# A change to a kernel

A Trainium2 kernel in raw Bass. Each change is traced through the code before it is run; then its result is given, and at the end why.

## The inputs

From the reference program:

~~~python
D_MODEL = 1024
BATCH = 1
SEQ = 1024
DEPTH = 1
DEC_BATCH = 8
DEC_SEQ = 8
PAST_LEN = 4096
PAGE_SIZE = 128
HEAD_DIM = 64
MIX_W = D_MODEL
H_A = 8
H_B = 4
H_C = 4
A_W = H_A * HEAD_DIM
B_W = H_B * HEAD_DIM
C_W = H_C * HEAD_DIM
DECAY_LORA = 32
AAA_LORA = 32
GATE_LORA = 96
A_SPLIT = (A_W, A_W, A_W, DECAY_LORA, AAA_LORA, GATE_LORA)
A_COLS = sum(A_SPLIT)
B_SPLIT = (B_W, B_W, B_W)
B_COLS = sum(B_SPLIT)
IDX_HEADS = 8
IDX_DIM = 64
C_SPLIT = (C_W, C_W, C_W, IDX_HEADS * IDX_DIM, IDX_DIM, IDX_HEADS)
C_COLS = sum(C_SPLIT)
W_IN = A_COLS + B_COLS + C_COLS
DIL_GROUPS = ((128, 1), (512, 4), (2048, 16))
WINDOW = max(w for w, _ in DIL_GROUPS)
TOPK_MAX = 256
Q_BLOCK = 128
N_BUCKETS = 32
REL_MAX_DIST = 4096
N_ATT_HEADS = H_B + H_C
D_FF = -(-(8 * D_MODEL) // (3 * 256)) * 256
PLE_DIM = 256
RMS_EPS = 1e-6
LN_EPS = 1e-5
GN_EPS = 64e-5
STATE_NAMES = ('a_wkv', 'a_shift', 'b_k', 'b_v', 'c_k', 'c_v', 'c_idx')
kernel_name = 'hymba_rwkv7_dilated_dsa_step'
~~~

The reference program's inputs, by name, type and shape:

~~~text
x_prompt: float32 [1, 1024, 1024]
x_sample: float32 [8, 8, 1024]
state_a_wkv: float32 [8, 1, 8, 64, 64]
state_a_shift: float32 [8, 1, 1696]
cache_b_k: float32 [8, 1, 2048, 4, 64]
cache_b_v: float32 [8, 1, 2048, 4, 64]
cache_c_k: float32 [320, 1, 128, 4, 64]
cache_c_v: float32 [320, 1, 128, 4, 64]
cache_c_idx: float32 [320, 1, 128, 64]
page_table: int32 [8, 32]
p_prompt: float32 [1, 1, 1024, 256]
p_sample: float32 [1, 8, 8, 256]
g_mix: float32 [1, 1024]
w_in: float32 [1, 1024, 3816]
mu_a: float32 [1, 1696]
w0_a: float32 [1, 512]
w2_a: float32 [1, 32, 512]
a0_a: float32 [1, 512]
a2_a: float32 [1, 32, 512]
g2_a: float32 [1, 96, 512]
kk_a: float32 [1, 512]
ka_a: float32 [1, 512]
rk_a: float32 [1, 8, 64]
lnx_g: float32 [1, 512]
lnx_b: float32 [1, 512]
idx_ln_g: float32 [1, 64]
idx_ln_b: float32 [1, 64]
rel_bias: float32 [32, 8]
w_out: float32 [1, 1024, 1024]
g_ffn: float32 [1, 1024]
w_gate: float32 [1, 1024, 2816]
w_up: float32 [1, 1024, 2816]
w_down: float32 [1, 2816, 1024]
g_ple: float32 [1, 1024]
w_ple_gate: float32 [1, 1024, 1024]
w_ple_proj: float32 [1, 256, 1024]
g_final: float32 [1024]
~~~

## The kernel

This version passes the check below. Parts that the changes do not touch are left out, as marked.

~~~python
from contextlib import ExitStack
import numpy as np
import concourse.bass as bass
from concourse import mybir
F32 = mybir.dt.float32
BF16 = mybir.dt.bfloat16
I32 = mybir.dt.int32
ALU = mybir.AluOpType
ACT = mybir.ActivationFunctionType
AX = mybir.AxisListType
P = 128
D_MODEL = 1024
SEQ = 1024
N_SEQ, DEC = 8, 8
# ... lines 15 to 17 left out
A_W, B_W, C_W = 512, 256, 256
# ... lines 19 to 22 left out
COL_QX = COL_C + 3 * C_W
# ... lines 24 to 28 left out
PAST = 4096
# ... lines 30 to 32 left out
KSEL = 256
NEG = -1e30
TAKEN = -3e38
PCH = 8
CHW = W_IN // PCH
def phase_input(nc, D):
    QT = SEQ // P
# ... lines 40 to 44 left out
        sb = lambda n, s, dt=F32: ctx.enter_context(nc.sbuf_tensor("i_" + n, s, dt))
        ps = lambda n, s: ctx.enter_context(nc.psum_tensor("i_" + n, s, F32))
        sem = lambda n: nc.alloc_semaphore("i_" + n)
# ... lines 48 to 52 left out
        ident = sb("ident", [P, P])
# ... lines 54 to 57 left out
        half = sb("half", [P, 1])
# ... lines 59 to 73 left out
        unsel = sb("unsel", [P, SEQ], BF16)
# ... lines 75 to 78 left out
        consts = sem("consts")
# ... lines 80 to 93 left out
        half_at = sem("half")
# ... lines 95 to 97 left out
        own_at = sem("own")
        unsel_at = sem("unsel")
        unsel_out = sem("unsel_out")
        score_out = sem("score_out")
        stored = [sem(f"stored{c}") for c in range(PCH)]
# ... lines 103 to 222 left out
                def own(ins):
                    own_n[0] += 1
                    ins.then_inc(own_at, 1)
                    dve.wait_ge(own_at, own_n[0])
# ... lines 227 to 260 left out
                def select(i, rounds):
                    L = P * (i + 1)
                    for r in rounds:
                        src = work if r else score
                        own(nc.vector.max(top8[:, :], src[:, 0:L]))
                        own(nc.vector.match_replace(work[:, 0:L], top8[:, :], src[:, 0:L], TAKEN))
# ... lines 267 to 344 left out
def phase_mlp(nc, D):
# ... lines 346 to 348 left out
    DC, DW = 4, D_MODEL // 4
    LAST = TILES - 1
    rows_of = lambda t: P if t < LAST else LIVE - LAST * P
    with ExitStack() as ctx:
        sb = lambda n, s, dt=F32: ctx.enter_context(nc.sbuf_tensor("m_" + n, s, dt))
        sem = lambda n: nc.alloc_semaphore("m_" + n)
# ... lines 355 to 364 left out
        ident = sb("ident", [P, P])
        gffn = sb("gffn", [P, KO])
        gple = sb("gple", [P, KO])
        half = sb("half", [P, 1])
# ... lines 369 to 421 left out
        units = [(0, t) for t in range(LAST)] + [(0, LAST)] + [(1, t) for t in range(LAST)] \
# ... lines 423 to 425 left out
        DBANKS = 5
# ... lines 427 to 557 left out
                def finish(t):
                    r = rows_of(t)
                    for b in range(2):
                        act.wait_ge(done, 2 * t + b + 1)
                        if t:
                            act.wait_ge(gated, 2 * t)
                        src = B[0:r, b, :] if t < LAST or b == 0 else B[64:P, b, :]
                        nc.scalar.activation(gate[0:r, 512 * b:512 * b + 512], src, ACT.Sigmoid).then_inc(sig_at, 1)
                    if t == LAST:
                        act.wait_ge(pp_done, 2 * t + 2)
                        nc.scalar.activation(ppx[0:64, :], B[64:P, 3, :], ACT.Copy).then_inc(ppx_at, 1)
                    act.wait_ge(summed, 2 * t + 2)
                    if t:
                        act.wait_ge(ms2_at, t)
                    act.wait_ge(squared, N1 + min(t + 2, N4))
                    nc.scalar.activation(junk[0:r, :], hres[0:r, t, :], ACT.Square, accum_out=ss2[0:r, :])\
                        .then_inc(squared2, 1)
# ... lines 575 to 867 left out
H_A = 8
# ... lines 869 to 877 left out
        self.eng, self.sem, self.n = eng, sem, 0
# ... lines 879 to 884 left out
        sb = lambda n, s, dt=F32: ctx.enter_context(nc.sbuf_tensor("a_" + n, s, dt))
# ... lines 886 to 888 left out
        self.last, self.unsel = sb("last", [P, SEQ]), sb("unsel", [P, SEQ], BF16)
# ... lines 890 to 893 left out
        self.S = {n: nc.alloc_semaphore("a_" + n) for n in names}
        self.nc, self.D = nc, D
    def load_first(self, sp):
        D, S = self.D, self.S
# ... lines 898 to 904 left out
        for dst, name in ((self.w2x, "w2x"), (self.a2x, "a2x"), (self.g2, "g2_a")):
# ... lines 906 to 908 left out
        nc, S = self.nc, self.S
# ... lines 910 to 924 left out
    chunks = lambda j: 1 if j == 0 else 2
# ... lines 926 to 931 left out
        sb = lambda n, s: ctx.enter_context(nc.sbuf_tensor("a_" + n, s, F32))
        ps = lambda n, s: ctx.enter_context(nc.psum_tensor("a_" + n, s, F32))
        sem = lambda n: nc.alloc_semaphore("a_" + n)
# ... lines 935 to 940 left out
        ident, low0, low0T, own = at("ident"), at("low0"), at("low0T"), at("own")
# ... lines 942 to 945 left out
        half = sb("half", [P, H_A])
# ... lines 947 to 949 left out
        kk, kksq, k2, ka, pv, rv, bv, qv = (sb(n, [P, A_W]) for n in ("kk", "kksq", "k2", "ka", "pv", "rv", "bv", "qv"))
# ... lines 951 to 961 left out
        N = sb("N", [P, 2, 2, A_W])
# ... lines 963 to 975 left out
        S = {n: sem(n) for n in (
            "st_in n_in v_in d dmu m lora loraT lT z sig cum exps kk sq ssk "
            "rsk kkn k2 p r b q rk bonus pown own owned bq pr evacB evacP mat mats LT1 L xt0 low vb lnb Wdone W Udone U Sdone "
            "Ydone yev ST yc ysq var rstd out stored cached stT stTe Zdone zev VUx Sxdone Sfin soT souT sout souted wkv "
            "const").split()}
# ... lines 981 to 1027 left out
                def store(j):
                    R, t0 = rows_of(j), row_at(j)
                    sp.wait_ge(S["out"], j + 1)
                    sp.dma_start(D["ymix"][t0:t0 + R, 0:A_W], out[0:R, :]).then_inc(S["stored"], 16)
# ... lines 1032 to 1470 left out
                def select(n):
                    for _, k in zip(range(n), rounds):
                        mix_.round_of(dve, k)
# ... lines 1474 to 1822 left out
def phase_mix(nc, D):
# ... lines 1824 to 1827 left out
FAR = PAST + DEC - 1
TCH, TCW = 9, 471
NT = TCH * TCW
SPAN = SEQ + P - 1
S_TOT = PAST + DEC
# ... lines 1833 to 1847 stand in the diff
    def bit(self, own, b):
        v, lo, hi = self.nc.vector, slice(0, 64), slice(64, P)
        cut = self.cut[:, :].bitcast(F32)
# ... lines 1851 to 1861 stand in the diff
            own(v.tensor_scalar(self.over[:, :], self.score[:, :], cut, None, ALU.is_gt, ALU.add,
                                accum_out=self.count[:, :]))
            own(v.tensor_copy(self.upper[:, :], self.count[hi, :]))
            own(v.tensor_scalar(self.upper[:, :], self.count[lo, :], self.upper[:, 0:1], None, ALU.add))
            own(v.tensor_scalar(self.room[lo, :], self.upper[:, :], -1.0, float(KSEL), ALU.mult, ALU.add))
        elif k == 1:
            own(v.tensor_scalar(self.same[:, :], self.score[:, :], cut, None, ALU.is_equal))
        elif k == 2:
            own(v.tensor_tensor_scan(self.rank[:, :], self.same[:, :], self.same[:, :], 0.0, ALU.add, ALU.max))
            own(v.tensor_tensor(self.upper[:, :], self.room[lo, :], self.rank[lo, self.width - 1:self.width], ALU.subtract))
            own(v.tensor_copy(self.room[hi, :], self.upper[:, :]))
        elif k == 3:
            own(v.scalar_tensor_tensor(self.same[:, :], self.rank[:, :], self.room[:, 0:1], self.same[:, :], ALU.is_le,
# ... lines 1875 to 1941 stand in the diff
                    sp.dma_start(bias[:, h, :], src).then_inc(table_in[h], 16)
                sp.dma_start(ident[:, :], D["ident"]).then_inc(S["consts"], 16)
                def load(i):
                    for kind, col in ((0, COL_B), (1, COL_C)):
# ... lines 1946 to 1949 left out
                sp.dma_start(kth.score[0:64, 0:S_HALF], D["s_score"][:, 0:S_HALF]).then_inc(s_score_in, 16)
                sp.dma_start(kth.score[64:P, :], D["s_score"][:, S_HALF:S_TOT]).then_inc(s_score_in, 16)
                for kind, col in ((0, COL_B + 2 * B_W), (1, COL_C + 2 * C_W)):
                    sp.dma_start(V[:, :, kind, :],
# ... lines 1954 to 2016 stand in the diff
                def own(ins):
# ... lines 2018 to 2131 stand in the diff
                        pe.wait_ge(table_in[h], 16)
# ... lines 2133 to 2139 stand in the diff
                    turn_rows(0, g)
# ... lines 2141 to 2156 stand in the diff
    CH = 2 * NCH
    KEYS = J * P
    TOT = KEYS + DEC
    COL = COL_C if sparse else COL_B
    KS, VS = 8, 12
    TURN_BANKS = (0, 1, 3, 4)
    LOGIT_BANKS = (2, 7)
    with ExitStack() as ctx:
        sb = lambda n, s, dt=F32: ctx.enter_context(nc.sbuf_tensor(f"{tag}_" + n, s, dt))
        sem = lambda n: nc.alloc_semaphore(f"{tag}_" + n)
        ident = sb("ident", [P, P])
# ... lines 2168 to 2173 left out
        bias = sb("bias", [P, TOT])
        logit = sb("logit", [P, 2, TOT])
# ... lines 2176 to 2178 left out
        PT = sb("PT", [P, 2, 4, P])
        PTn = sb("PTn", [DEC, P])
        mx = sb("mx", [P, 2, NCH + 1])
        nmx = sb("nmx", [P, 2])
        den = sb("den", [P, 2])
        rden = sb("rden", [P, 2])
# ... lines 2185 to 2188 left out
        turned, turned_out = sem("turned"), sem("turned_out")
        if sparse:
            spread = sb("spread", [P, 2, P])
            spreadb = sb("spreadb", [P, 2, P], BF16)
            unsel = sb("unsel", [P, TOT], BF16)
            pages = sb("pages", [P, N_SEQ], I32)
            part = sb("part", [P, 1])
            idx4 = sb("idx4", [P, N_SEQ], I32)
# ... lines 2197 to 2202 stand in the diff
        keysT_out = [sem(f"keysT_out{i}") for i in range(2)]
        K_in = [sem(f"K_in{n}") for n in range(KS)]
        V_in = [sem(f"V_in{n}") for n in range(VS)]
        def source(name, g, c, n):
            return D[name][4 * g + n].rearrange("(p j) w -> p j w", j=J)[:, 4 * c:4 * c + 4, :]
        with nc.Block() as block:
# ... lines 2209 to 2214 left out
            def load_small(eng):
                eng.dma_start(ident[:, :], D["ident"]).then_inc(new_in, 16)
                eng.dma_start(new[:, :], D["proj"][SEQ:SEQ + 64, COL:COL + B_COLS]).then_inc(new_in, 16)
                if sparse:
                    eng.dma_start(spread[:, :, :], D["spread"]).then_inc(spread_in, 16)
                    for k in range(2):
                        eng.dma_start(unsel[64 * k:64 * k + 64, :], D["s_unsel"]).then_inc(unsel_in, 16)
# ... lines 2222 to 2242 left out
                def values(numbers):
                    for k in numbers:
                        if k >= VS:
                            eng.wait_ge(S["pv"], (k - VS) // 4 + 1)
                        piece_dma(eng, "c_v" if sparse else "b_v", k, Vp[:, k % VS, :], V_in[k % VS])
# ... lines 2248 to 2252 left out
            def _(sp):
# ... lines 2254 to 2261 left out
                c0 = A_W + (B_W if sparse else 0)
                sp.dma_start(D["ymix"][SEQ + 64:ROWS, c0:c0 + B_W], D["x"][SEQ + 64:ROWS, 0:B_W])\
                    .then_inc(pad_stored, 16)
                for g in range(2):
                    sp.wait_ge(S["out"], g + 1)
                    r0 = SEQ + 32 * g
                    sp.dma_start(D["ymix"][r0:r0 + 32, c0:c0 + B_W], out[:, :]).then_inc(S["stored"], 16)
                sp.wait_ge(S["stored"], 32)
                sp.wait_ge(pad_stored, 16)
            @block.gpsimd
            def _(pool):
                nc.gpsimd.memset(Qb[:, :, :, :], 0.0).then_inc(zeroed, 1)
# ... lines 2274 to 2279 stand in the diff
                    load_small(act)
                    load_bias(act)
                    load_late(act)
# ... lines 2283 to 2289 left out
                def softmax(g):
                    act.wait_ge(S["nmx"], g + 1)
                    nc.scalar.activation(logit[:, g, :], logit[:, g, :], ACT.Exp, bias=nmx[:, g:g + 1],
                                         accum_out=den[:, g:g + 1]).then_inc(S["prob"], 1)
# ... lines 2294 to 2299 left out
                for k in range(CH):
                    act.wait_ge(S["probT"], k + 1)
                    if k >= 2:
                        act.wait_ge(S["pv"], k - 1)
                    nc.scalar.activation(PT[:, k % 2, :, :],
                                         B[:, TURN_BANKS[k % 4], :].rearrange("p (j q) -> p j q", j=4),
                                         ACT.Copy).then_inc(S["PT"], 1)
            @block.vector
            def _(dve):
                own_n = [0]
                def own(ins):
# ... lines 2311 to 2316 stand in the diff
                    if ch >= 2:
                        dve.wait_ge(S["products"], ch - 1)
                    nc.vector.tensor_copy(KpT[:, ch % 2, n, i, :], B[:, TURN_BANKS[b % 4], :])\
                        .then_inc(keysT_out[i], 1)
                def logits(g, c):
                    last, s = c == NCH, g * (NCH + 1) + c
                    cols = slice(KEYS, TOT) if last else slice(512 * c, 512 * c + 512)
                    b = bias[:, cols] if last else \
                        bias[:, 0:KEYS].rearrange("q (p j) -> q j p", j=J)[:, 4 * c:4 * c + 4, :]
                    w = DEC if last else 512
                    src, dst = B[:, LOGIT_BANKS[s % 2], 0:w], logit[:, g, cols]
                    if not last:
                        src, dst = (x.rearrange("q (j p) -> q j p", j=4) for x in (src, dst))
                    if last:
                        dve.wait_ge(S["newT"], g + 1)
                    else:
                        dve.wait_ge(S["products"], g * NCH + c + 1)
                    nc.vector.tensor_tensor_reduce(out=dst, in0=src, in1=b, scale=1.0, scalar=-3e38, op0=ALU.add,
                                                   op1=ALU.max, accum_out=mx[:, g, c:c + 1]).then_inc(S["logit"], 1)
# ... lines 2336 to 2340 left out
                def finish(g):
                    dve.wait_ge(S["prob"], g + 1)
                    own(nc.vector.reciprocal(rden[:, g:g + 1], den[:, g:g + 1]))
                    dve.wait_ge(S["PTn"], g + 1)
                    nc.vector.tensor_copy(PTn[:, :], B[0:DEC, 5, 0:P]).then_inc(S["rden"], 1)
                    dve.wait_ge(S["out_new"], g + 1)
                    if g == 0:
                        dve.wait_ge(masks_in, 32)
                    nc.vector.scalar_tensor_tensor(on[:, :], B[:, 6, 0:B_W], rden[:, g:g + 1], hmask[:, :], ALU.mult,
                                                   ALU.mult).then_inc(S["on"], 1)
                    dve.wait_ge(S["picked"], g + 1)
                    if g:
                        dve.wait_ge(S["stored"], 16)
                    nc.vector.tensor_copy(out[:, :], B[0:32, 5, 0:B_W]).then_inc(S["out"], 1)
# ... lines 2355 to 2366 left out
                for pair in range(2):
                    for k in range(2):
                        rows = slice(64 * k, 64 * k + 64)
                        h = 2 * pair + k
                        nc.vector.tensor_scalar(
                            Qb[rows, pair, :, 8 * h:8 * h + 8],
                            B[rows, 5, 64 * pair:64 * pair + 64].rearrange("p (n t) -> p n t", n=N_SEQ), 0.125, None,
                            ALU.mult).then_inc(turned_out, 1)
                    nc.vector.tensor_copy(KnT[:, pair, :], B[:, 5, P + 64 * pair:P + 64 * pair + 64])\
                        .then_inc(turned_out, 1)
                for ch in range(CH):
# ... lines 2378 to 2380 left out
                    if ch == 0:
                        dve.wait_ge(S["bias_in"], 16 * 4 * DEC)
                    if ch:
                        logits((ch - 1) // NCH, (ch - 1) % NCH)
# ... lines 2385 to 2390 stand in the diff
                finish(0)
                finish(1)
            @block.tensor
            def _(pe):
                mm_ = lambda o, l, r, s=True, e=True: nc.tensor.matmul(o, l, r, start=s, stop=e)
                tp = nc.tensor.transpose
# ... lines 2397 to 2451 left out
                def turn_probs(k):
                    g, c = k // NCH, k % NCH
                    if k >= 4:
                        pe.wait_ge(S["PT"], k - 3)
                    if c == 0:
                        pe.wait_ge(S["prob"], g + 1)
                    for j in range(4):
                        mm = tp(B[:, TURN_BANKS[k % 4], P * j:P * j + P], logit[:, g, 512 * c + P * j:512 * c + P * j + P],
                                ident[:, :])
                    mm.then_inc(S["probT"], 1)
# ... lines 2462 to 2491 left out
def phase_index_c(nc, D, mix_):
    J = PAST // P
    NQ = 4
    STEPS = NQ * N_SEQ
    TOT = PAST + DEC
    with ExitStack() as ctx:
        sb = lambda n, s, dt=F32: ctx.enter_context(nc.sbuf_tensor("x_" + n, s, dt))
        sem = lambda n: nc.alloc_semaphore("x_" + n)
# ... lines 2500 to 2504 left out
        table_out, stored = mix_.S["table_out"], mix_.S["score_out"]
        ident = sb("ident", [P, P])
# ... lines 2507 to 2527 left out
        with nc.Block() as block:
# ... lines 2529 to 2611 left out
            def _(pe):
# ... lines 2613 to 2644 left out
                for s in range(STEPS):
# ... lines 2646 to 2650 left out
                    mm_(B[:, 2 + s % 2, :], qd[:, s % N_SEQ, :], kxT[:, s % 2, :]).then_inc(products, 1)
# ... lines 2652 to 2657 left out
                pe.wait_ge(relun_at, 1)
                for n in range(N_SEQ):
# ... lines 2660 to 2667 stand in the diff
           "last_score": (P, SEQ), "s_score": (64, S_TOT)}
# ... lines 2669 to 2676 stand in the diff
    block = i[:, None] // 64 == i[None, :] // 64
    low = (i[:, None] < i[None, :]) & block
# ... lines 2679 to 2710 left out
    sparse = np.where(dist >= 0, 0.0, NEG)
# ... lines 2712 to 2762 left out
def program(nc, D, phases=None):
# ... lines 2764 to 2771 left out
    D = {n: nc.dram_tensor(n, a.shape, mybir.dt.from_np(a.dtype), kind="ExternalInput").ap()
         for n, a in arrays.items()}
    for n, shape in SCRATCH.items():
        D[n] = nc.dram_tensor(n, shape, F32, kind="Internal").ap()
    for n, shape in SCRATCH_BF16.items():
        D[n] = nc.dram_tensor(n, shape, BF16, kind="Internal").ap()
    for n, shape in OUTPUTS.items():
        D[n] = nc.dram_tensor(n, shape, F32, kind="ExternalOutput").ap()
# ... lines 2780 to 2796 left out
~~~

## The check

Each version is built for the chip and then run in the instruction-level simulator with its race detector on. The run must end, and the outputs must be finite and agree with the reference within bounds. A version can fail by a data race, a semaphore race, a deadlock, NaN or inf, wrong values, a read of memory that it has not written, or a refusal by the build. The simulator fills memory that was never written with NaN and refuses most reads of bytes that still belong to an earlier tile.

## Change 1, to the kernel above

~~~diff
--- before.py
+++ after.py
@@ -1833,15 +1833,24 @@
 S_HALF = PAST // 2
 S_BITS = 32
 S_STEPS = S_BITS + 5
+S_EARLY = 22
 class Kth:
     def __init__(self, nc, sb, tag, width):
         self.nc, self.width = nc, width
         self.score, self.same = sb(tag + "score", [P, width]), sb(tag + "same", [P, width])
         self.rank = sb(tag + "rank", [P, width])
         self.over = sb(tag + "over", [P, width], BF16)
-        self.cut, self.step = sb(tag + "cut", [P, 1], I32), sb(tag + "step", [64, 1], I32)
+        self.cut, self.move = sb(tag + "cut", [P, 1], I32), sb(tag + "move", [64, 1], I32)
         self.count, self.upper = sb(tag + "count", [P, 1]), sb(tag + "upper", [64, 1])
         self.room = sb(tag + "room", [P, 1])
+        self.unsel, self.fresh = sb(tag + "unsel", [P, S_HALF], BF16), sb(tag + "fresh", [P, DEC], BF16)
+    def step(self, own, k):
+        if k == 0:
+            self.start(own)
+        if k < S_BITS:
+            self.bit(own, S_BITS - 1 - k)
+        else:
+            self.finish(own, k - S_BITS)
     def start(self, own):
         own(self.nc.vector.memset(self.cut[:, :], 0))
         own(self.nc.vector.memset(self.score[0:64, S_HALF:self.width], -3.4028234e38))
@@ -1851,11 +1860,11 @@
         own(v.tensor_scalar(self.over[:, :], self.score[:, :], cut, None, ALU.is_ge, ALU.add, accum_out=self.count[:, :]))
         own(v.tensor_copy(self.upper[:, :], self.count[hi, :]))
         own(v.tensor_scalar(self.upper[:, :], self.count[lo, :], self.upper[:, 0:1], KSEL - 0.5, ALU.add, ALU.is_lt))
-        own(v.tensor_scalar(self.step[:, :], self.upper[:, :], float(2 ** b) if b < 31 else -1.0, None, ALU.mult))
-        own(v.scalar_tensor_tensor(self.cut[lo, :], self.step[:, :], 2 ** (b - 1) if b else 0, self.cut[lo, :],
+        own(v.tensor_scalar(self.move[:, :], self.upper[:, :], float(2 ** b) if b < 31 else -1.0, None, ALU.mult))
+        own(v.scalar_tensor_tensor(self.cut[lo, :], self.move[:, :], 2 ** (b - 1) if b else 0, self.cut[lo, :],
                                    ALU.bitwise_xor, ALU.bitwise_xor))
         own(v.tensor_scalar(self.cut[hi, :], self.cut[lo, :], 0, None, ALU.bitwise_xor))
-    def finish(self, own, k, unsel, fresh):
+    def finish(self, own, k):
         v, lo, hi = self.nc.vector, slice(0, 64), slice(64, P)
         cut = self.cut[:, :].bitcast(F32)
         if k == 0:
@@ -1875,67 +1884,69 @@
                                        ALU.mult))
             own(v.tensor_tensor(self.same[:, :], self.same[:, :], self.over[:, :], ALU.add))
         else:
-            own(v.tensor_scalar(unsel, self.same[:, 0:S_HALF].rearrange("q (p j) -> q j p", j=PAST // P), 0.5, NEG,
+            own(v.tensor_scalar(self.unsel[:, :].rearrange("q (j p) -> q j p", p=64),
+                                self.same[:, 0:S_HALF].rearrange("q (p j) -> q j p", j=PAST // P), 0.5, NEG,
                                 ALU.is_lt, ALU.mult))
-            own(v.tensor_scalar(fresh, self.same[hi, S_HALF:self.width], 0.5, NEG, ALU.is_lt, ALU.mult))
-def phase_prompt(nc, D):
+            own(v.tensor_scalar(self.fresh[hi, :], self.same[hi, S_HALF:self.width], 0.5, NEG, ALU.is_lt, ALU.mult))
+def phase_prompt(nc, D, kth):
     QT = SEQ // P
     FIRST = KSEL // P
     LAST = QT - 1
-    units = [(i, kind, h) for i in range(QT) for kind in range(2) for h in range(4)]
-    N = len(units)
+    pairs = [(i, kind, r) for i in range(QT) for kind in range(2) for r in range(2)]
+    M = len(pairs)
+    NG = 4
+    ROWS_AT = ((0, 1), (2,), (3,), ())
     with ExitStack() as ctx:
         sb = lambda n, s, dt=F32: ctx.enter_context(nc.sbuf_tensor("p_" + n, s, dt))
         ps = lambda n, s: ctx.enter_context(nc.psum_tensor("p_" + n, s, F32))
         sem = lambda n: nc.alloc_semaphore("p_" + n)
         ident = sb("ident", [P, P])
         identb = sb("identb", [P, P], BF16)
+        flip = sb("flip", [P, P])
         bias = sb("bias", [P, 8, SPAN])
         rows = sb("rows", [P, 2, 2, 2 * B_W])
-        KT = sb("KT", [64, 8, SEQ])
+        KT = sb("KT", [P, 4, SEQ])
         V = sb("V", [P, QT, 2, B_W])
-        QTt = sb("QTt", [64, 2, 8, P])
-        logit = sb("logit", [P, 2, SEQ])
-        prob = sb("prob", [P, 2, SEQ])
-        PT = sb("PT", [P, 2, QT, P])
+        QTt = sb("QTt", [P, 2, 4, P])
+        prob = sb("prob", [P, 2, 2, SEQ])
+        PT = sb("PT", [P, 2, 2, QT, P])
         unsel = sb("unsel", [P, 2, SEQ], BF16)
-        kth = Kth(nc, sb, "s_", S_HALF + DEC)
-        s_unsel = sb("s_unsel", [P, S_HALF], BF16)
-        s_fresh = sb("s_fresh", [P, DEC], BF16)
-        mx = sb("mx", [P, 2])
-        nmx = sb("nmx", [P, 2])
-        den = sb("den", [P, 2, 4])
-        rden = sb("rden", [P, 2, 4])
+        mx = sb("mx", [P, 2, 2])
+        nmx = sb("nmx", [P, 2, 2])
+        den = sb("den", [P, 4, 4])
+        rden = sb("rden", [P, 4, 4])
+        outT = sb("outT", [P, 2, P])
         out = sb("out", [P, 2, B_W])
         psS = ps("psS", [P, 2, 1024])
         psP = ps("psP", [P, 2, 512])
-        psO = ps("psO", [P, 2, 512])
+        psO = ps("psO", [P, 2, P])
+        psR = ps("psR", [P, 2, P])
         S = {n: sem(n) for n in (
-            "consts identb turned_out logits logit nmx prob PT pv rden out own s_steps probT_bank").split()}
+            "consts identb rowsT rows_out logits logit nmx prob probT PT pv outT rden own").split()}
         rows_in = [sem(f"rows_in{u}") for u in range(2)]
         unsel_in = [sem(f"unsel_in{u}") for u in range(2)]
-        V_in = sem("V_in")
-        s_score_in, s_unsel_out = sem("s_score_in"), sem("s_unsel_out")
-        turns = sem("turns")
+        V_in, s_score_in, flip_in, flipped = (sem(n) for n in ("V_in", "s_score_in", "flip_in", "flipped"))
         stored = [sem(f"stored{u}") for u in range(2)]
-        NG = 4
-        probT_no, banks = {}, 0
-        for n, (i, _, _) in enumerate(units):
-            for b in range(i // 4 + 1):
-                probT_no[n, b] = banks
-                banks += 1
-        flip = prob[:, 0, 0:P]
-        chunks = [(h, c0, min(512, SPAN - c0)) for h in range(8) for c0 in range(0, SPAN, 512)]
-        flip_in, flipped = sem("flip_in"), sem("flipped")
         table_in = [sem(f"table_in{h}") for h in range(8)]
         flipped_out = [sem(f"flipped_out{e}") for e in range(2)]
+        probT_no, outs_no, banks = {}, {}, 0
+        for m, (i, _, _) in enumerate(pairs):
+            if m >= 3 and m % 2:
+                outs_no[m // 2 - 1] = banks
+                banks += 1
+            for u in range(2):
+                for b in range(i // 4 + 1):
+                    probT_no[m, u, b] = banks
+                    banks += 1
+        outs_no[M // 2 - 1] = banks
+        chunks = [(h, c0, min(512, SPAN - c0)) for h in range(8) for c0 in range(0, SPAN, 512)]
         def flipped_chunk(m):
             h, c0, w = chunks[m]
             return psS[:, m % 4 // 2, m % 2 * 512:m % 2 * 512 + w], bias[:, h, c0:c0 + w]
         with nc.Block() as block:
             @block.sync
             def _(sp):
-                sp.dma_start(flip, D["flip"]).then_inc(flip_in, 16)
+                sp.dma_start(flip[:, :], D["flip"]).then_inc(flip_in, 16)
                 for h in range(8):
                     t = D["table"][h, FAR - SEQ - P + 2:FAR - SEQ - P + 3]
                     src = bass.AP(t.tensor, t.offset, [[1, P], [1, SPAN]])
@@ -1954,63 +1965,85 @@
                                  D["proj"][0:SEQ, col:col + B_W].rearrange("(i p) n -> p i n", p=P)).then_inc(V_in, 16)
                 for i in range(QT):
                     if i >= FIRST:
-                        sp.wait_ge(S["logits"], 8 * (i - 1))
+                        sp.wait_ge(S["logits"], 4 * (i - 1))
                         sp.dma_start(unsel[:, i % 2, 0:(i + 1) * P], D["unsel"][i * P:(i + 1) * P, 0:(i + 1) * P])\
                             .then_inc(unsel_in[i % 2], 16)
                     if i + 2 < QT:
-                        sp.wait_ge(turns, NG * (i + 1))
+                        sp.wait_ge(S["rowsT"], NG * (i + 1))
                         load(i + 2)
-                    if i == LAST:
-                        sp.wait_ge(S["s_steps"], 1)
-                        to = D["s_unsel"][:, 0:PAST].rearrange("q (j h p) -> h q j p", h=2, p=64)
-                        for half in range(2):
-                            sp.dma_start(to[half], s_unsel[64 * half:64 * half + 64, :].rearrange("q (j p) -> q j p", p=64))\
-                                .then_inc(s_unsel_out, 16)
-                        sp.dma_start(D["s_unsel"][:, PAST:S_TOT], s_fresh[64:P, :]).then_inc(s_unsel_out, 16)
                     for kind in range(2):
-                        n = 2 * i + kind
-                        sp.wait_ge(S["out"], n + 1)
+                        sp.wait_ge(S["PT"], outs_no[2 * i + kind] + 1)
                         sp.dma_start(D["ymix"][i * P:(i + 1) * P, A_W + kind * B_W:A_W + (kind + 1) * B_W],
                                      out[:, kind, :]).then_inc(stored[kind], 16)
                 for kind in range(2):
                     sp.wait_ge(stored[kind], 16 * QT)
-                sp.wait_ge(s_unsel_out, 48)
             @block.scalar
             def _(act):
-                def turned_rows(i, g):
-                    act.wait_ge(turns, NG * i + g + 1)
-                    src = psO[0:64, 1, :].rearrange("p (h t) -> p h t", h=4)
-                    kind = g // 2
-                    if g % 2 == 0:
-                        ins = nc.scalar.activation(QTt[:, i % 2, 4 * kind:4 * kind + 4, :], src, ACT.Copy, scale=0.125)
+                def rows_evac(i, g):
+                    kind, key = g // 2, g % 2
+                    act.wait_ge(S["rowsT"], NG * i + g + 1)
+                    if key:
+                        ins = nc.scalar.activation(KT[:, 2 * kind:2 * kind + 2, i * P:(i + 1) * P], psR[:, :, :], ACT.Copy)
                     else:
-                        ins = nc.scalar.activation(KT[:, 4 * kind:4 * kind + 4, i * P:(i + 1) * P], src, ACT.Copy)
-                    ins.then_inc(S["turned_out"], 1)
+                        ins = nc.scalar.activation(QTt[:, i % 2, 2 * kind:2 * kind + 2, :], psR[:, :, :], ACT.Copy,
+                                                   scale=0.125)
+                    ins.then_inc(S["rows_out"], 1)
+                def exponent(m, u):
+                    i, kind, r = pairs[m]
+                    L, g = P * (i + 1), m // 2
+                    act.wait_ge(S["nmx"], 2 * m + u + 1)
+                    if r == 0 and u == 0 and g >= 4:
+                        act.wait_ge(S["rden"], g - 3)
+                    nc.scalar.activation(prob[:, m % 2, u, 0:L], prob[:, m % 2, u, 0:L], ACT.Exp,
+                                         bias=nmx[:, m % 2, u:u + 1],
+                                         accum_out=den[:, g % 4, 2 * r + u:2 * r + u + 1]).then_inc(S["prob"], 1)
+                def probs_evac(m, u):
+                    i = pairs[m][0]
+                    for b in range(i // 4 + 1):
+                        w, no = min(4, i + 1 - 4 * b), probT_no[m, u, b]
+                        act.wait_ge(S["probT"], no + 1)
+                        if m >= 2:
+                            act.wait_ge(S["pv"], m - 1)
+                        nc.scalar.activation(PT[:, m % 2, u, 4 * b:4 * b + w, :],
+                                             psP[:, no % 2, 0:w * P].rearrange("p (j q) -> p j q", j=w),
+                                             ACT.Copy).then_inc(S["PT"], 1)
+                def outs_evac(g):
+                    act.wait_ge(S["pv"], 2 * g + 2)
+                    if g:
+                        act.wait_ge(S["probT"], outs_no[g - 1] + 1)
+                    nc.scalar.activation(outT[:, :, :], psO[:, :, :], ACT.Copy)\
+                        .then_inc(S["outT"], 1)
+                def finished(g):
+                    i, kind, _ = pairs[2 * g]
+                    no = outs_no[g]
+                    act.wait_ge(S["probT"], no + 1)
+                    act.wait_ge(S["rden"], g + 1)
+                    if i >= 1:
+                        act.wait_ge(stored[kind], 16 * i)
+                    for h in range(4):
+                        ins = nc.scalar.activation(out[:, kind, 64 * h:64 * h + 64], psP[:, no % 2, 64 * h:64 * h + 64],
+                                                   ACT.Copy, scale=rden[:, g % 4, h:h + 1])
+                    ins.then_inc(S["PT"], 1)
                 for m in range(1, len(chunks), 2):
                     act.wait_ge(flipped, m + 1)
                     src, dst = flipped_chunk(m)
                     nc.scalar.activation(dst, src, ACT.Copy).then_inc(flipped_out[1], 1)
                 for g in range(NG):
-                    turned_rows(0, g)
-                for n, (i, kind, h) in enumerate(units):
-                    L = P * (i + 1)
-                    act.wait_ge(S["nmx"], n + 1)
-                    if n >= 2:
-                        act.wait_ge(S["probT_bank"], probT_no[n - 2, units[n - 2][0] // 4] + 1)
-                    if h == 0 and i >= 1:
-                        act.wait_ge(S["rden"], 2 * i + kind - 1)
-                    nc.scalar.activation(prob[:, n % 2, 0:L], logit[:, n % 2, 0:L], ACT.Exp, bias=nmx[:, n % 2:n % 2 + 1],
-                                         accum_out=den[:, kind, h:h + 1]).then_inc(S["prob"], 1)
-                    for b in range(i // 4 + 1):
-                        w = min(4, i + 1 - 4 * b)
-                        act.wait_ge(S["probT_bank"], probT_no[n, b] + 1)
-                        if n >= 2:
-                            act.wait_ge(S["pv"], n - 1)
-                        nc.scalar.activation(PT[:, n % 2, 4 * b:4 * b + w, :],
-                                             psP[:, probT_no[n, b] % 2, 0:w * P].rearrange("p (j q) -> p j q", j=w),
-                                             ACT.Copy).then_inc(S["PT"], 1)
-                    if kind == 0 and i < LAST:
-                        turned_rows(i + 1, h)
+                    rows_evac(0, g)
+                for m, (i, kind, r) in enumerate(pairs):
+                    exponent(m, 0)
+                    exponent(m, 1)
+                    if m >= 3 and m % 2:
+                        finished(m // 2 - 1)
+                    probs_evac(m, 0)
+                    if m and pairs[m - 1][2]:
+                        outs_evac(m // 2 - 1)
+                    for g in ROWS_AT[m % 4]:
+                        if i < LAST:
+                            rows_evac(i + 1, g)
+                    probs_evac(m, 1)
+                outs_evac(M // 2 - 1)
+                finished(M // 2 - 1)
             @block.vector
             def _(dve):
                 own_n = [0]
@@ -2018,114 +2051,111 @@
                     own_n[0] += 1
                     ins.then_inc(S["own"], 1)
                     dve.wait_ge(S["own"], own_n[0])
-                def logits(n):
-                    i, kind, h = units[n]
+                def logits(m, u):
+                    i, kind, r = pairs[m]
                     L = P * (i + 1)
-                    dve.wait_ge(S["logits"], n + 1)
-                    if n >= 2:
-                        dve.wait_ge(S["prob"], n - 1)
+                    dve.wait_ge(S["logits"], m + 1)
+                    if m >= 2:
+                        dve.wait_ge(S["probT"], probT_no[m - 2, u, pairs[m - 2][0] // 4] + 1)
                     off = SEQ - i * P - P
                     nc.vector.tensor_tensor_reduce(
-                        out=logit[:, n % 2, 0:L], in0=psS[:, n % 2, 0:L],
-                        in1=bias[:, 4 * kind + h, off + P - 1:off + P - 1 + L],
-                        scale=1.0, scalar=-3e38, op0=ALU.add, op1=ALU.max, accum_out=mx[:, n % 2:n % 2 + 1])\
+                        out=prob[:, m % 2, u, 0:L], in0=psS[:, u, 0:L],
+                        in1=bias[:, 4 * kind + 2 * r + u, off + P - 1:off + P - 1 + L],
+                        scale=1.0, scalar=-3e38, op0=ALU.add, op1=ALU.max, accum_out=mx[:, m % 2, u:u + 1])\
                         .then_inc(S["logit"], 1)
-                    dve.wait_ge(S["logit"], n + 1)
-                    nc.vector.tensor_scalar(nmx[:, n % 2:n % 2 + 1], mx[:, n % 2:n % 2 + 1], -1.0, None, ALU.mult)\
+                    dve.wait_ge(S["logit"], 2 * m + u + 1)
+                    nc.vector.tensor_scalar(nmx[:, m % 2, u:u + 1], mx[:, m % 2, u:u + 1], -1.0, None, ALU.mult)\
                         .then_inc(S["nmx"], 1)
-                def finish(i, kind):
-                    n = 8 * i + 4 * kind + 3
-                    dve.wait_ge(S["prob"], n + 1)
-                    nc.vector.reciprocal(rden[:, kind, :], den[:, kind, :]).then_inc(S["rden"], 1)
-                    dve.wait_ge(S["rden"], 2 * i + kind + 1)
-                    dve.wait_ge(S["pv"], n + 1)
-                    if i >= 1:
-                        dve.wait_ge(stored[kind], 16 * i)
-                    nc.vector.tensor_tensor(out[:, kind, :].rearrange("p (h e) -> p h e", h=4),
-                                            psO[:, 0, 0:B_W].rearrange("p (h e) -> p h e", h=4),
-                                            rden[:, kind, :].unsqueeze(2).to_broadcast([P, 4, 64]), ALU.mult)\
-                        .then_inc(S["out"], 1)
-                def select_sample(k):
-                    if k == 0:
-                        kth.start(own)
-                        dve.wait_ge(s_score_in, 32)
-                    if k < S_BITS:
-                        kth.bit(own, S_BITS - 1 - k)
-                    else:
-                        kth.finish(own, k - S_BITS, s_unsel[:, :].rearrange("q (j p) -> q j p", p=64), s_fresh[64:P, :])
-                    if k == S_STEPS - 1:
-                        nc.vector.memset(kth.count[:, :], 0.0).then_inc(S["s_steps"], 1)
+                def finish(g):
+                    dve.wait_ge(S["prob"], 4 * g + 4)
+                    nc.vector.reciprocal(rden[:, g % 4, :], den[:, g % 4, :]).then_inc(S["rden"], 1)
                 weight = [0]
-                for i, _, _ in units:
+                for i, _, _ in pairs:
                     weight.append(weight[-1] + i + 1)
-                steps_at = [min(S_STEPS, (S_STEPS + 1) * w // weight[N - 8]) for w in weight]
+                steps_at = [S_EARLY * w // weight[M] for w in weight]
                 for m in range(0, len(chunks), 2):
                     dve.wait_ge(flipped, m + 1)
                     src, dst = flipped_chunk(m)
                     nc.vector.tensor_copy(dst, src).then_inc(flipped_out[0], 1)
                 dve.wait_ge(S["consts"], 16)
                 nc.vector.tensor_copy(identb[:, :], ident[:, :]).then_inc(S["identb"], 1)
-                for n, (i, kind, h) in enumerate(units):
-                    logits(n)
-                    for k in range(steps_at[n], steps_at[n + 1]):
-                        select_sample(k)
-                    if h == 1 and n >= 4:
-                        finish(*units[n - 2][0:2])
-                finish(LAST, 1)
+                for m in range(M):
+                    logits(m, 0)
+                    logits(m, 1)
+                    if m >= 2 and m % 2 == 0:
+                        finish(m // 2 - 1)
+                    for k in range(steps_at[m], steps_at[m + 1]):
+                        if k == 0:
+                            dve.wait_ge(s_score_in, 32)
+                        kth.step(own, k)
+                finish(M // 2 - 1)
             @block.tensor
             def _(pe):
+                mm_ = lambda o, l, r, s=True, e=True: nc.tensor.matmul(o, l, r, start=s, stop=e)
+                tp = nc.tensor.transpose
+                halves = (slice(0, 64), slice(64, P))
                 def turn_rows(i, g):
+                    kind, key = g // 2, g % 2
                     if g == 0:
                         pe.wait_ge(rows_in[i % 2], 32 * (i // 2 + 1))
                     if i or g:
-                        pe.wait_ge(S["turned_out"], NG * i + g)
-                    for j in range(4):
-                        col = g % 2 * B_W + 64 * j
-                        mm = nc.tensor.transpose(psO[0:64, 1, j * P:(j + 1) * P],
-                                                 rows[:, i % 2, g // 2, col:col + 64], ident[:, :])
-                    mm.then_inc(turns, 1)
-                def product(n):
-                    i, kind, h = units[n]
+                        pe.wait_ge(S["rows_out"], NG * i + g)
+                    for r in range(2):
+                        col = key * B_W + P * r
+                        mm = tp(psR[:, r, :], rows[:, i % 2, kind, col:col + P], ident[:, :])
+                    mm.then_inc(S["rowsT"], 1)
+                def product(m):
+                    i, kind, r = pairs[m]
                     L = P * (i + 1)
-                    if n >= 2:
-                        pe.wait_ge(S["logit"], n - 1)
-                    if kind == 0 and h == 0:
-                        pe.wait_ge(S["turned_out"], NG * (i + 1))
+                    if m:
+                        pe.wait_ge(S["logit"], 2 * m)
+                    if kind == 0 and r == 0:
+                        pe.wait_ge(S["rows_out"], NG * (i + 1))
                     masked = kind == 1 and i >= FIRST
-                    if masked and h == 0:
+                    if masked and r == 0:
                         pe.wait_ge(unsel_in[i % 2], 16 * ((i - FIRST) // 2 + 1))
                     for c0 in range(0, L, 512):
                         w = min(512, L - c0)
-                        dst = psS[:, n % 2, c0:c0 + w]
-                        mm = nc.tensor.matmul(dst, QTt[:, i % 2, 4 * kind + h, :], KT[:, 4 * kind + h, c0:c0 + w],
-                                              start=True, stop=not masked)
+                        for u in range(2):
+                            mm = mm_(psS[:, u, c0:c0 + w], QTt[halves[u], i % 2, 2 * kind + r, :],
+                                     KT[halves[u], 2 * kind + r, c0:c0 + w], True, not masked)
                         if masked:
-                            mm = nc.tensor.matmul(dst, identb[:, :], unsel[:, i % 2, c0:c0 + w], start=False,
-                                                  stop=True)
+                            for u in range(2):
+                                mm = mm_(psS[:, u, c0:c0 + w], identb[:, :], unsel[:, i % 2, c0:c0 + w], False, True)
                     mm.then_inc(S["logits"], 1)
-                def turn_probs(n):
-                    i = units[n][0]
-                    pe.wait_ge(S["prob"], n + 1)
+                def turn_probs(m, u):
+                    i = pairs[m][0]
+                    pe.wait_ge(S["prob"], 2 * m + u + 1)
                     for b in range(i // 4 + 1):
-                        w, m = min(4, i + 1 - 4 * b), probT_no[n, b]
-                        if m >= 2:
-                            pe.wait_ge(S["PT"], m - 1)
+                        w, no = min(4, i + 1 - 4 * b), probT_no[m, u, b]
+                        if no >= 2:
+                            pe.wait_ge(S["PT"], no - 1)
                         for j in range(w):
                             c = (4 * b + j) * P
-                            mm = nc.tensor.transpose(psP[:, m % 2, j * P:(j + 1) * P], prob[:, n % 2, c:c + P],
-                                                     ident[:, :])
-                        mm.then_inc(S["probT_bank"], 1)
-                def values(n):
-                    i, kind, h = units[n]
-                    pe.wait_ge(S["PT"], probT_no[n, i // 4] + 1)
-                    if n == 0:
+                            mm = tp(psP[:, no % 2, j * P:(j + 1) * P], prob[:, m % 2, u, c:c + P], ident[:, :])
+                        mm.then_inc(S["probT"], 1)
+                def values(m):
+                    i, kind, r = pairs[m]
+                    g = m // 2
+                    pe.wait_ge(S["PT"], probT_no[m, 1, i // 4] + 1)
+                    if m == 0:
                         pe.wait_ge(V_in, 32)
-                    if h == 0 and n >= 4:
-                        pe.wait_ge(S["out"], n // 4)
+                    if r == 0 and g >= 1:
+                        pe.wait_ge(S["outT"], g)
                     for j in range(i + 1):
-                        mm = nc.tensor.matmul(psO[:, 0, 64 * h:64 * h + 64], PT[:, n % 2, j, :],
-                                              V[:, j, kind, 64 * h:64 * h + 64], start=(j == 0), stop=(j == i))
+                        for u in range(2):
+                            h = 2 * r + u
+                            mm = mm_(psO[halves[u], r, :], V[:, j, kind, 64 * h:64 * h + 64],
+                                     PT[:, m % 2, u, j, :], j == 0, j == i)
                     mm.then_inc(S["pv"], 1)
+                def turn_outs(g):
+                    no = outs_no[g]
+                    pe.wait_ge(S["outT"], g + 1)
+                    if no >= 2:
+                        pe.wait_ge(S["PT"], no - 1)
+                    for r in range(2):
+                        mm = tp(psP[:, no % 2, P * r:P * r + P], outT[:, r, :], ident[:, :])
+                    mm.then_inc(S["probT"], 1)
                 pe.wait_ge(flip_in, 16)
                 for m, (h, c0, w) in enumerate(chunks):
                     if c0 == 0:
@@ -2133,7 +2163,7 @@
                     if m >= 4:
                         pe.wait_ge(flipped_out[m % 2], m // 2 - 1)
                     src, _ = flipped_chunk(m)
-                    nc.tensor.matmul(src, flip, bias[:, h, c0:c0 + w], start=True, stop=True).then_inc(flipped, 1)
+                    mm_(src, flip[:, :], bias[:, h, c0:c0 + w]).then_inc(flipped, 1)
                 pe.wait_ge(S["consts"], 16)
                 pe.wait_ge(S["identb"], 1)
                 for g in range(NG):
@@ -2141,16 +2171,22 @@
                 for e in range(2):
                     pe.wait_ge(flipped_out[e], len(chunks) // 2)
                 product(0)
-                for n, (i, kind, h) in enumerate(units):
-                    if n + 1 < N:
-                        product(n + 1)
-                    if kind == 0 and i < LAST:
-                        turn_rows(i + 1, h)
-                    turn_probs(n)
-                    if n:
-                        values(n - 1)
-                values(N - 1)
-def phase_sample(nc, D, sparse):
+                for m, (i, kind, r) in enumerate(pairs):
+                    if m + 1 < M:
+                        product(m + 1)
+                    if m >= 3 and m % 2:
+                        turn_outs(m // 2 - 1)
+                    if i < LAST and ROWS_AT[m % 4]:
+                        turn_rows(i + 1, ROWS_AT[m % 4][0])
+                    turn_probs(m, 0)
+                    if m:
+                        values(m - 1)
+                    if i < LAST and ROWS_AT[m % 4][1:]:
+                        turn_rows(i + 1, ROWS_AT[m % 4][1])
+                    turn_probs(m, 1)
+                values(M - 1)
+                turn_outs(M // 2 - 1)
+def phase_sample(nc, D, sparse, kth=None):
     tag = "c" if sparse else "b"
     J = (PAST if sparse else WB) // P
     NCH = J // 4
@@ -2197,6 +2233,8 @@
             idx = sb("pieces", [P, N_SEQ, NCH], I32)
             idx_in, idx_at = sem("idx_in"), sem("idx")
             spread_in, unsel_in, spread_at = sem("spread_in"), sem("unsel_in"), sem("spread")
+        else:
+            s_steps, s_unsel_out = sem("s_steps"), sem("s_unsel_out")
         pad_stored = sem("pad_stored")
         names = "bias_in keysT products logit nmx prob probT PT pv newT PTn out_new rden on picked out stored own".split()
         S = {n: sem(n) for n in names}
@@ -2274,6 +2312,14 @@
                 if sparse:
                     pool.wait_ge(idx_at, NCH + 1)
                     load_pieces(pool)
+                else:
+                    pool.wait_ge(s_steps, 1)
+                    to = D["s_unsel"][:, 0:PAST].rearrange("q (j h p) -> h q j p", h=2, p=64)
+                    for half in range(2):
+                        pool.dma_start(to[half], kth.unsel[64 * half:64 * half + 64, :].rearrange("q (j p) -> q j p", p=64))\
+                            .then_inc(s_unsel_out, 16)
+                    pool.dma_start(D["s_unsel"][:, PAST:S_TOT], kth.fresh[64:P, :]).then_inc(s_unsel_out, 16)
+                    pool.wait_ge(s_unsel_out, 48)
             @block.scalar
             def _(act):
                 if not sparse:
@@ -2311,6 +2357,12 @@
                     own_n[0] += 1
                     ins.then_inc(S["own"], 1)
                     dve.wait_ge(S["own"], own_n[0])
+                steps = iter(range(S_EARLY, S_STEPS))
+                def select(count):
+                    for _, k in zip(range(count), steps):
+                        kth.step(own, k)
+                        if k == S_STEPS - 1:
+                            nc.vector.memset(kth.count[:, :], 0.0).then_inc(s_steps, 1)
                 def evac_keys(k, i):
                     ch, n, b = k // 4, k % 4, 2 * k + i
                     dve.wait_ge(S["keysT"], b + 1)
@@ -2385,6 +2437,8 @@
                         if c == 0:
                             logits(g - 1, NCH)
                             greatest(g - 1)
+                    if not sparse:
+                        select(2)
                 logits(1, NCH - 1)
                 logits(1, NCH)
                 greatest(1)
@@ -2660,8 +2714,11 @@
                     mm = mm_(B[0:64, 5, 0:DEC], Wb[0:64, n, 0:64], relun[:, n * DEC:(n + 1) * DEC], n == 0,
                              n == N_SEQ - 1)
                 mm.then_inc(new_weighed, 1)
-def phase_sample_b(nc, D):
-    phase_sample(nc, D, False)
+def phase_attend(nc, D):
+    with ExitStack() as ctx:
+        kth = Kth(nc, lambda n, s, dt=F32: ctx.enter_context(nc.sbuf_tensor(n, s, dt)), "k_", S_HALF + DEC)
+        phase_prompt(nc, D, kth)
+        phase_sample(nc, D, False, kth)
 def phase_sample_c(nc, D):
     phase_sample(nc, D, True)
 SCRATCH = {"table": (8, NT), "ymix": (ROWS, D_MODEL), "h1": (ROWS, D_MODEL),
@@ -2669,8 +2726,8 @@
 SCRATCH_BF16 = {"unsel": (SEQ, SEQ), "s_unsel": (64, S_TOT)}
 OUTPUTS = {"proj": (ROWS, W_IN), "y": (ROWS, D_MODEL), "o_wkv_p": (8, 64, 64), "o_wkv_s": (N_SEQ, 8, 64, 64),
            "o_bk": (N_SEQ, WB, B_W), "o_bv": (N_SEQ, WB, B_W)}
-PHASES = {"input": phase_input, "mix": phase_mix, "prompt": phase_prompt,
-          "sample_b": phase_sample_b, "sample_c": phase_sample_c, "mlp": phase_mlp}
+PHASES = {"input": phase_input, "mix": phase_mix, "attend": phase_attend,
+          "sample_c": phase_sample_c, "mlp": phase_mlp}
 def mix_constants(a):
     f = np.float32
     i = np.arange(P)
~~~

### Trace

1. The diff, in its order.
   - Constants: `S_EARLY = 22` is added, and `S_STEPS` stays 37.
   - `Kth`: `step` the tensor becomes `move`, `unsel` and `fresh` become members, and a `step()` method drives `start`, `bit` and `finish`.
   - `phase_prompt`, buffers: work goes by `pairs` of heads (M = 32). `KT`, `QTt`, `prob`, `PT`, `den`, `rden`, `outT` and `flip` are reshaped or new. `psO` and `psR` are [P,2,P], and `outs_no` interleaves output transposes into the `psP` banks.
   - SP: the unsel load waits on `logits` 4*(i-1), row loads wait on `rowsT`, and stores wait on `S["PT"]`. The s_unsel store is removed.
   - ACT, DVE and PE streams are rewritten for pairs. The early Kth steps stay on DVE.
   - `phase_sample`: Pool stores s_unsel, and DVE runs the remaining Kth steps by `select(2)`.
   - `phase_attend` merges the two phases under one `Kth`.

2. Kth step counts. `steps_at = S_EARLY * w // weight[M]` goes from 0 to 22. In sample_b, `steps` runs from 22 to 36, which is 15 steps. With `WB` = 2048 (the largest dilated window; its own line is left out), J = 16, NCH = 4 and CH = 8, so `select(2)` offers 16 places. `zip(range(count), steps)` asks the range first, so no step is dropped between calls. Step 36 is `finish(own, 4)`, followed by the memset that raises `s_steps`.

3. Is any Kth byte read before it is written? `start` memsets `score[0:64, S_HALF:width]`. The two score DMAs fill the rest, and `dve.wait_ge(s_score_in, 32)` precedes `kth.step(own, 0)`. The memset and the DMAs touch different bytes. `unsel` is written in full by the last step, as is `fresh[64:P]`; Pool waits on `s_steps` before reading them. `move` replaces the old `step` tensor in every use, so the method name does not collide with it.

4. Space in the prompt phase. Per partition, `KT` shrinks by 16384 bytes, `QTt` by 4096, and the 8192 of `logit` are gone. `prob` and `PT` grow by 8192 each, while `flip` and `outT` add 1536. The phase shrinks overall.

5. Do `psO` and `psR`, 1024 bytes each, share a bank? At m = 1, ACT's `rows_evac(1, 2)` reads `psR` while PE's `values(0)` may write `psO`, with no wait between them. A shared bank would be the collision the Trainium skill describes under PSUM. Placement by raw allocation is not shown, so this stays a possibility.

6. Products by halves. `QTt[halves[u]]` and `KT[halves[u]]` start on the same partition, 0 or 64. The outputs `psS[:, 0, c0]` and `psS[:, 1, c0]` lie two banks apart, so the two row tiles write different banks. `psO[halves[u], r, :]` interleaves accumulation groups in disjoint quadrants, and the Trainium skill's PSUM page makes groups in different quadrants independent.

7. Numbering of `psP` banks with i//4 = 0. m = 0 takes 0, 1; m = 1 takes 2, 3; m = 2 takes 4, 5. m = 3 takes `outs_no[0]` = 6, then 7, 8; m = 4 takes 9, 10. m = 5 takes `outs_no[1]` = 11, then 12, 13; m = 6 takes 14, 15. m = 7 takes `outs_no[2]` = 16, then 17, 18; m = 8 takes 19, 20; m = 9 takes `outs_no[3]` = 21. PE's loop places `turn_outs(m // 2 - 1)` before `turn_probs(m, 0)`, and ACT places `finished` before `probs_evac(m, 0)`. `S["PT"]` therefore rises in number order.

8. `den` and `rden` slots. `exponent` for g >= 4 waits `rden` g - 3, so `finish(g - 4)` has read slot g % 4. `finish(g)` overwrites `rden[g % 4]` only after `prob` 4g + 4. ACT raises that at m = 2g + 1, after `finished(g - 4)` at m = 2g - 5 on the same FIFO queue. The slots close.

9. Can the new store wait hold up a load that PE needs? SP is one in-order stream. In iteration i it issues the unsel load, the row load for i + 2, then two stores, each after `sp.wait_ge(S["PT"], outs_no[2 * i + kind] + 1)`. The unsel load for i = 2 (FIRST = 256 // 128 = 2) is thus issued only after iteration 1's store of kind 1, which needs `S["PT"]` >= `outs_no[3]` + 1 = 22.

10. What raises `S["PT"]` to 22? The increments numbered 0 to 20 come from evacuations through m = 8. The 22nd is `finished(3)`, in ACT's iteration m = 9, and it waits `S["probT"]` >= 22. That count comes from `turn_outs(3)`, which PE runs at m = 9 because 9 // 2 - 1 = 3. ACT's later `probs_evac(9, 0)` stands behind `finished(3)` and cannot supply the count; its own transposes also follow `turn_outs(3)` on PE.

11. What stands before `turn_outs(3)` on PE? Iteration 9 begins with `product(m + 1)`, that is `product(10)`. `pairs[10]` is (2, 1, 0): i = 2, kind = 1, r = 0. There `masked = kind == 1 and i >= FIRST` is true, so PE runs `pe.wait_ge(unsel_in[i % 2], 16 * ((i - FIRST) // 2 + 1))`, which is `unsel_in[0]` >= 16. Only the SP load for i = 2 raises that semaphore to 16; nothing earlier increments `unsel_in[0]`, since no load is issued for i = 0 or 1.

12. The circle: PE at `product(10)` waits for the unsel load; SP, behind the store of (1, kind 1), waits for `PT` 22; ACT at `finished(3)` waits for `probT` 22; PE would raise that only after `product(10)`. Does anything reach this point earlier and break it? The store of (1, kind 0) needs `outs_no[2]` + 1 = 17, raised at m = 7, so SP does pass it. SP then stops at the next wait. The removed code finished that store on DVE from `psO`, by waits on `pv` and `prob`; the new path needs an extra PE transpose placed after the product. Every edge is program order on one queue or a semaphore wait, so timing cannot open the circle.

13. Earlier iterations do progress. `product(6)` at m = 5 has i = 1 and is unmasked, so it needs no unsel. `product(8)` waits `rows_out` 12, reached at ACT m = 6. PE, ACT and SP therefore arrive at m = 9.

14. Weighing: the bank-sharing question of step 5 depends on placement and is only possible. The circle of steps 9 to 12 holds on every schedule at the first masked query tile. The forecast is that the run stops with PE, ACT and SP waiting on each other.

Verdict before the run: it deadlocks (chance of passing: 3 in 100).

### Result

The version deadlocked.

~~~text
DeadlockException: Deadlock detected!
simulate(): machine quiescent with 17 timeline(s) still parked — deadlock:
  Core 0: ACT waits for PE, PE waits for SP, SP waits for ACT.
  The program has branches, so an instruction said to be still to come may never run.
  Core 0: ACT is stuck at I-9211 (EventSemaphore, just before kernel.py:2024): p_probT (Sem108) is 21 and must be >= 22. PE I-10607 (Matmult, kernel.py:2157) would add 1, but comes 6 instructions after I-10600, where PE is stuck; 90 more instructions would add to it.
  Core 0: PE is stuck at I-10600 (Matmult, kernel.py:2094): p_unsel_in0 (Sem116) is 0 and must be >= 16. SP I-8985 (DMACopy, kernel.py:1969) would add 16, but comes 1 instruction after I-8983, where SP is stuck; 2 more instructions would add to it.
  Core 0: SP is stuck at I-8983 (DMACopy, kernel.py:1976): p_PT (Sem109) is 21 and must be >= 22. ACT I-9215 (Activation, kernel.py:2024) would add 1, but comes 4 instructions after I-9211, where ACT is stuck; 90 more instructions would add to it.
  Core 0: PL is stuck at I-11552 (EventSemaphore, just before kernel.py:2311): barrier_Pool_Activation_PE_DVE_SP_gather (Sem96) is 0 and must be >= 4. 
~~~

## Trying a fix

Steps 9 to 12 found this circle. PE at 2094 needs p_unsel_in0 16; SP's load at 1969 stands behind the store at 1976, which needs p_PT 22; ACT at 2024 needs p_probT 22 from `turn_outs(3)`, behind PE's wait. The next tile's mask must load before the current tile's stores.

~~~diff
--- before.py
+++ after.py
@@ -1965,8 +1965,9 @@
                                  D["proj"][0:SEQ, col:col + B_W].rearrange("(i p) n -> p i n", p=P)).then_inc(V_in, 16)
                 for i in range(QT):
-                    if i >= FIRST:
-                        sp.wait_ge(S["logits"], 4 * (i - 1))
-                        sp.dma_start(unsel[:, i % 2, 0:(i + 1) * P], D["unsel"][i * P:(i + 1) * P, 0:(i + 1) * P])\
-                            .then_inc(unsel_in[i % 2], 16)
+                    k = i + 1
+                    if FIRST <= k < QT:
+                        sp.wait_ge(S["logits"], 4 * (k - 1))
+                        sp.dma_start(unsel[:, k % 2, 0:(k + 1) * P], D["unsel"][k * P:(k + 1) * P, 0:(k + 1) * P])\
+                            .then_inc(unsel_in[k % 2], 16)
                     if i + 2 < QT:
                         sp.wait_ge(S["rowsT"], NG * (i + 1))
~~~

The mask of tile k is now issued after the stores of tile k - 2, whose last count comes at pair 4k - 3, while PE asks for the mask at pair 4k + 1. The wait for 4(k - 1) products still covers every reader of the slot from tile k - 2. Masks for k = 2 to 7 keep their counts. The doubt of step 5, `psO` and `psR` sharing a bank, stays open. Chance of passing: 79 in 100.

The patched version passed the check.

The run confirms that the circle is gone and that no second fault shows; the patched version was not run on a chip. The patch cures the fault and gives up no part of the change: the moved mask's wait is met by a product that PE runs before the transposes the row load waits for. "must load before the current tile's stores" is too strong: `turn_outs` placed before `product(m + 1)` would also open the circle.

## Why change 1 failed

The rule is in the code: an in-order queue cannot pass an unmet wait. In the earlier kernel SP had the same order, but DVE finished the tile: PE ran `values(15)` in trip 16, while the first masked product, 20, came in trip 19. The Trainium skill's hang page lists unsatisfiable semaphore waits as a cause, so a chip would hang too.

The trace in hindsight. The forecast of the trace was right, and by the real cause; steps 9 to 12 decided it. Step 2 rested on a left-out `WB` line and said so. The bank doubt of step 5 was left open: the patched version leaves the `psO` and `psR` declarations as they are and passed the same check, but that check's list of faults does not name a bank collision and the placement is not printed, so the doubt is not settled here.

To carry over. When a store's source comes to depend on an extra step placed later on another engine's queue, check whether a load queued behind that store feeds a wait standing before that step.
